# A change to a kernel

A Trainium2 kernel in raw Bass. Each change is traced through the code before it is run; then its result is given, and at the end why.

## The inputs

From the reference program:

~~~python
D_MODEL = 2048
BATCH = 1
SEQ = 256
DEPTH = 2
CHUNK = 64
EPS = 1e-6
NEG_INF = -1e30
RET_HEADS = 8
RET_DK = D_MODEL // 16
RET_DV = D_MODEL // 16
RET_QK = RET_HEADS * RET_DK
RET_WIDTH = RET_HEADS * RET_DV
ROPE_BASE = 10000.0
POOL_WIDTH = D_MODEL - RET_WIDTH
POOL_WINDOWS = (2, 4, 8, 16)
POOL_GROUPS = len(POOL_WINDOWS)
POOL_GROUP_DIM = POOL_WIDTH // POOL_GROUPS
ATTN_HEADS = 32
KV_HEADS = 4
HEAD_DIM = D_MODEL // ATTN_HEADS
WINDOW = 128
WINDOW_CHUNKS = WINDOW // CHUNK
D_FF = 4 * D_MODEL
EVEN_IN = 2 * RET_QK + 2 * RET_WIDTH + POOL_WIDTH
ODD_IN = (ATTN_HEADS + 2 * KV_HEADS) * HEAD_DIM
N_EVEN = (DEPTH + 1) // 2
N_ODD = DEPTH // 2
kernel_name = "hybrid_retention_pool_swa_trunk"
_drawn_inputs = setup_inputs
def setup_inputs(seed: int = 0) -> dict:
    key = jax.random.key(seed)
    ks = jax.random.split(key, 16)
    f32 = jnp.float32
    nrm = lambda k, shape, scale: (jax.random.normal(k, shape, f32) * scale)
    return {
        "x": nrm(ks[0], (BATCH, SEQ, D_MODEL), 1.0),
        "mix_norm": 1.0 + nrm(ks[1], (DEPTH, D_MODEL), 0.05),
        "mlp_norm": 1.0 + nrm(ks[2], (DEPTH, D_MODEL), 0.05),
        "w1": nrm(ks[3], (DEPTH, D_MODEL, D_FF), D_MODEL ** -0.5),
        "w2": nrm(ks[4], (DEPTH, D_FF, D_MODEL), D_FF ** -0.5),
        "rp_w_in": nrm(ks[5], (N_EVEN, D_MODEL, EVEN_IN), D_MODEL ** -0.5),
        "pool_w": nrm(ks[6], (N_EVEN, POOL_GROUPS, POOL_GROUP_DIM, POOL_GROUP_DIM), POOL_GROUP_DIM ** -0.5),
        "pool_scale": 1.0 + nrm(ks[7], (N_EVEN, POOL_WIDTH), 0.1),
        "rp_w_out": nrm(ks[8], (N_EVEN, D_MODEL, D_MODEL), D_MODEL ** -0.5),
        "attn_w_qkv": nrm(ks[9], (N_ODD, D_MODEL, ODD_IN), D_MODEL ** -0.5),
        "attn_b_qkv": nrm(ks[10], (N_ODD, ODD_IN), 0.02),
        "attn_sinks": nrm(ks[11], (N_ODD, ATTN_HEADS), 0.5),
        "attn_w_o": nrm(ks[12], (N_ODD, D_MODEL, D_MODEL), D_MODEL ** -0.5),
        "attn_b_o": nrm(ks[13], (N_ODD, D_MODEL), 0.02),
        "final_norm": 1.0 + nrm(ks[14], (D_MODEL,), 0.05),
    }
def setup_inputs(seed=0):
    import zlib
    import numpy as np
    out = dict(_drawn_inputs(seed))
    spreads = {}
    factors = {'attn_b_qkv': 5.333, 'attn_sinks': 8.0, 'attn_b_o': 4.639}
    for name, (base, spread) in spreads.items():
        noise = np.random.default_rng([zlib.crc32(name.encode()), seed]).standard_normal(out[name].shape)
        drawn = base * np.exp(spread * noise) if base else spread * noise
        out[name] = __import__('jax').numpy.asarray(drawn.astype(out[name].dtype))
    for name, factor in factors.items():
        out[name] = (out[name] * factor).astype(out[name].dtype)
    return out
~~~

## The kernel

This version passes the check below. Parts that the changes do not touch are left out, as marked.

~~~python
from contextlib import ExitStack
import numpy as np
import concourse.bass as bass
from concourse import mybir
F32 = mybir.dt.float32
F32R = mybir.dt.float32r
ACT = mybir.ActivationFunctionType
ALU = mybir.AluOpType
AX_X = mybir.AxisListType.X
P = 128
D = 2048
S = 256
EPS = 1e-6
NEG_INF = -1e30
TT = S // P
KT = D // P
COLS = 512
SLABS = 8
SK = KT // SLABS
RING = 4
G4 = D // COLS
CHUNK = 64
HEADS, DK = 8, 128
POOL_WINDOWS = (2, 4, 8, 16)
PG = 256
TAIL = POOL_WINDOWS[-1]
KV, HD = 4, 64
D_FF = 4 * D
N_IN = 10
N_OUT = N_IN
N_MLP0 = N_OUT + G4
N_QKV = N_MLP0 + 2 * D_FF // COLS
N_WO = N_QKV + 5
N_MLP1 = N_WO + G4
N_END = N_MLP1 + 2 * D_FF // COLS
IN_COLS = [0, 1024, 2048, 512, 1536, 2560, 4096, 4608, 3072, 3584]
IN_POSTS = [1, 2, 2, 3, 4, 4, 4, 4, 5, 6]
def posts(n):
    if isinstance(n, int) and n < N_IN:
        return IN_POSTS[n]
    return n - 3
T_IN, H_IN = 8, 8
T_OUT, H_OUT = T_IN + 20, H_IN + 6
# ... lines 44 to 48 left out
def build_program(nc, x, gains, w1, w2, w_in, pool_w, pool_gain, w_out, w_qkv, b_qkv, sink_cols, w_o, b_o,
                  final_gain, ident_c, rotary_c, decay_c, window_c, out):
    with ExitStack() as ctx:
        def sb(name, shape, dt=F32):
            return ctx.enter_context(nc.sbuf_tensor(name, shape, dt))
        def sem(name):
            return ctx.enter_context(nc.semaphore(name))
# ... lines 56 to 58 left out
        xs = sb("xs", [P, TT, D])
        a_hi = sb("a_hi", [P, KT, S], F32R)
        a_lo = sb("a_lo", [P, KT, S], F32R)
        b_hi = sb("b_hi", [P, KT, S], F32R)
        b_lo = sb("b_lo", [P, KT, S], F32R)
# ... lines 64 to 66 left out
        ident = sb("ident", [P, P])
        gain = sb("gain", [P, 4, KT])
        pool_g = sb("pool_g", [P, 8])
        sinks = sb("sinks", [P, 4 * KV])
        sumsq = sb("sumsq", [P, 5, TT * G4])
        meansq = sb("meansq", [P, 5, TT])
        rms = sb("rms", [P, 5, TT])
# ... lines 74 to 80 stand in the diff
            v = scratch[:, off[0]:off[0] + n]
            off[0] += n
            if len(shape) == 2:
                v = v.rearrange("p (a b) -> p a b", a=shape[0])
            if len(shape) == 3:
                v = v.rearrange("p (a b c) -> p a b c", a=shape[0], b=shape[1])
            return v
# ... lines 88 to 90 left out
        decay = part(HEADS, S)
        window = part(4, 2 * P + TAIL)
        pool_m = part(4, 2, PG)
        trig = part(TT, 2, DK // 2)
        r_p = part(2, S + P)
        diffT = part(4, S)
        rot = part(TT, 4, DK // 2)
        off[0] = 0
        bias = part(2560)
        bo = part(D)
# ... lines 101 to 107 stand in the diff
        tb = [ctx.enter_context(nc.psum_tensor(f"tb{i}", [P, COLS], F32)) for i in range(2)]
# ... lines 109 to 114 stand in the diff
        hi_done = sem("hi_done")
        lo_done = sem("lo_done")
        slab_done = sem("slab_done")
        evac_done = sem("evac_done")
        post_done = sem("post_done")
        t_full = sem("t_full")
        t_free = sem("t_free")
        op_hi = sem("op_hi")
        aux_full = sem("aux_full")
        aux_free = sem("aux_free")
        sumsq_done = sem("sumsq_done")
        mean_done = sem("mean_done")
        rms_done = sem("rms_done")
        rstd_done = sem("rstd_done")
        p_done = sem("p_done")
        p_used = sem("p_used")
        o_out = sem("o_out")
        o_centred = sem("o_centred")
        o_square = sem("o_square")
        o_var = sem("o_var")
        o_std = sem("o_std")
        e_in = sem("e_in")
# ... lines 137 to 143 stand in the diff
            return acc[:, bass.ds((n % 2) * (2 * COLS) + t * COLS, COLS)] if not isinstance(n, int) \
                else acc[:, (n % 2) * 2 * COLS + t * COLS:(n % 2) * 2 * COLS + (t + 1) * COLS]
        def cols(t, start, size):
            return t[:, :, start:start + size] if isinstance(start, int) else t[:, :, bass.ds(start, size)]
        def rows(t, start, size):
# ... lines 149 to 159 stand in the diff
                    rr = slice(r, r + SK * P) if isinstance(r, int) else bass.ds(r, SK * P)
                    cc = slice(col, col + COLS) if isinstance(col, int) else bass.ds(col, COLS)
                    sp.dma_start(raw[:, s, :, :],
                                 w[rr, cc].rearrange("(k p) c -> p k c", p=P)).then_inc(raw_in[s], 16)
            for n in range(N_IN):
# ... lines 165 to 167 left out
            def mlp(layer, n0):
                with sp.Fori(0, 4) as q:
                    with sp.Fori(0, G4) as g:
                        load(q * 8 + g + n0, w1[layer], 0, q * D + g * COLS)
                    with sp.Fori(0, G4) as g:
                        load(q * 8 + g + (n0 + 4), w2[layer], q * D, g * COLS)
            mlp(0, N_MLP0)
            load(N_QKV, w_qkv, 0, D)
            for g in range(G4):
                load(g + (N_QKV + 1), w_qkv, 0, g * COLS)
# ... lines 178 to 194 stand in the diff
            pool.wait_ge(mixer_in, 32)
            pool.wait_ge(rstd_done, 3)
            pool.wait_ge(t_free, T_QKV + 2)
            for t in range(TT):
                last = pool.tensor_tensor(xs[:, t, :], xs[:, t, :], bo, ALU.add)
            last.then_inc(bo_added, 1)
            pool.wait_ge(post_done, posts(N_WO - 1))
            pool.dma_start(fin_gain, final_gain.partition_broadcast(P)).then_inc(final_in, 16)
        @block.tensor
        def _(pe):
            def group(n, x_hi, x_lo, after, before={}):
                for s in range(SLABS):
                    if s in before:
                        before[s]()
                    if s == 0 and (not isinstance(n, int) or n >= 2):
                        pe.wait_ge(evac_done, n - 1)
                    pe.wait_ge(lo_done, SLABS * n + s + 1)
                    for k in range(SK):
                        kt = s * SK + k
                        for t in range(TT):
# ... lines 215 to 218 left out
                            mm = pe.matmul(acc_of(n, t), x_lo[:, kt, tok], hi, start=False, stop=(kt == KT - 1))
                    mm.then_inc(slab_done, 1)
                    if s in after:
                        after[s]()
            def transposes(T, src, ready, value):
                pe.wait_ge(ready, value)
                if not isinstance(T, int) or T > 0:
                    pe.wait_ge(t_free, T)
                for k in range(4):
                    for t in range(TT):
                        c = (k % 2) * S + t * P
                        mm = pe.transpose(tb[k // 2][:, c:c + P], src(k, t), ident[:])
                    if k % 2:
                        mm.then_inc(t_full, 1)
            def z_tile(k, t):
                return z[:, t, k * P:(k + 1) * P]
            def zr_tile(k, t):
# ... lines 236 to 245 stand in the diff
            def scores(h2, U, kq_ready):
                pe.wait_ge(t_free, kq_ready)
                if U:
# ... lines 249 to 254 left out
            def values(h2, Hd):
                for i in range(2):
# ... lines 257 to 262 left out
                    mm = pe.matmul(o[1], r_p[:, i, S:S + P], v[1], start=False, stop=True)
                    if h < 3:
                        mm.then_inc(p_used, 1)
# ... lines 266 to 277 left out
            def pooling(n, T, U):
                def differences():
                    pe.wait_ge(evac_done, n)
                    if U:
                        pe.wait_ge(aux_free, U)
                    for c in range(4):
# ... lines 284 to 288 left out
                        mm = pe.matmul(d[:, P:P + TAIL], z0, window[:, g, 2 * P:2 * P + TAIL],
                                       start=False, stop=True, skip_group_check=True)
                        if c % 2:
                            mm.then_inc(aux_full, 1)
                def mapped():
                    pe.wait_ge(aux_free, U + 2)
                    pe.wait_ge(t_free, T)
                    for a in range(2):
                        g = 2 * (n - 7) + a
                        for d in range(2):
                            for c in range(2):
                                mm = pe.matmul(tb[a][:, d * S:(d + 1) * S], pool_m[:, g, c, d * P:(d + 1) * P],
# ... lines 301 to 307 stand in the diff
                elif n in (3, 6):
                    after = retention(n, T, U, Hd)
                    T, U, Hd = T + 2, U + 4, Hd + 4
# ... lines 311 to 321 stand in the diff
            def wide(n0, x_hi, x_lo, T, n_ops):
                with pe.Fori(0, G4 - 1) as i:
                    group(i + (n0 + 1), x_hi, x_lo, z_post(i + (n0 + 1), i * 2 + T) if n_ops else {})
            group(N_OUT, b_hi, b_lo, z_post(N_OUT, T), need(T + 2))
            wide(N_OUT, b_hi, b_lo, T_OUT, 2)
            def mlp(n0, T0):
# ... lines 328 to 338 left out
                n1, T2 = n0 + 24, T1 + 24
# ... lines 340 to 342 left out
            n1, T = mlp(N_MLP0, T_OUT + 6)
# ... lines 344 to 347 left out
            def attention(n, g, T, U):
                def scores(two):
                    pe.wait_ge(aux_free, U + 2 * two)
                    for side in range(2):
                        rows_ = slice(side * HD, (side + 1) * HD)
                        for a in range(2):
                            for c in range(2):
# ... lines 355 to 357 left out
                                mm = pe.matmul(aux[side][:, o:o + P], a_qT[rows_, 4 * a + chunk, :],
                                               a_kT[rows_, g, win, :], start=True, stop=True)
                        mm.then_inc(aux_full, 1)
                def probs(two):
                    T1 = T + 2 + 3 * two
                    pe.wait_ge(t_free, T1)
# ... lines 364 to 370 stand in the diff
                    pe.wait_ge(t_free, T1)
                    for c in range(2):
                        chunk = 2 * two + c
                        win = (0, 0, 1, 2)[chunk]
                        o = tb[0].rearrange("p (k t) -> p k t", k=4)[:, :, c * CHUNK:(c + 1) * CHUNK]
                        for side in range(2):
                            v = v_pad[:, win * KV + g, (1 - side) * HD:(1 - side) * HD + P]
                            pr = probT[:, 4 * side:4 * side + 4, :].rearrange("p (a c) r -> p a c r", c=2)[:, :, c, :]
                            mm = pe.matmul(o, v, pr, start=(side == 0), stop=(side == 1))
                    mm.then_inc(t_full, 1)
                def run(*steps):
                    return lambda: [f(i) for f, i in steps]
                def queries():
                    transposes(T, z_tile, post_done, posts(n - 1))
# ... lines 385 to 401 stand in the diff
            wide(n1, b_hi, b_lo, T, 0)
        @block.scalar
        def _(act):
            def group(n, after):
                for s in range(SLABS):
                    act.wait_ge(raw_in[s], (n + 1) * 16)
                    if not isinstance(n, int) or n > 0 or s >= RING:
                        act.wait_ge(slab_done, SLABS * n + (s + 1 - RING))
                    act.copy(w_hi[:, s % RING, :, :], raw[:, s, :, :]).then_inc(hi_done, 1)
                    if s in after:
                        for f in after[s]:
                            f()
            def evac(n, func=ACT.Copy, norm=None):
                def run():
                    act.wait_ge(slab_done, SLABS * n)
                    if norm is not None:
                        act.wait_ge(rstd_done, norm + 1)
                    if not isinstance(n, int) or n >= 2:
                        act.wait_ge(post_done, posts(n - 2))
                    for t in range(TT):
                        s = 1.0 if norm is None else rstd[:, norm, t:t + 1]
                        last = act.activation(z[:, t, :], acc_of(n - 1, t), func, scale=s)
                    last.then_inc(evac_done, 1)
                return run
            def split(T, H, hi, kt, scales=None, halves=2):
                def run():
                    for b in range(halves):
# ... lines 429 to 431 left out
                        else:
                            for k in range(2):
                                last = act.activation(rows(hi, kt + 2 * b + k, 1), tb[b][:, k * S:(k + 1) * S]
                                                      .rearrange("p (k t) -> p k t", k=1), ACT.Identity,
                                                      scale=scales(2 * b + k))
                        last.then_inc(op_hi, 1)
                return run
            def squares(norm, g, src, ready, value):
                def run():
                    for t in range(TT):
                        act.drain()
                        if t == 0:
                            act.wait_ge(ready, value)
                        s = t * G4 + g
                        s = sumsq[:, norm, s:s + 1] if isinstance(s, int) else sumsq[:, norm, bass.ds(s, 1)]
                        last = act.activation(junk[:], src(t), ACT.Square, accum_out=s)
                    act.drain().then_inc(sumsq_done, 1)
                return run
            def root(norm):
                def run():
                    act.wait_ge(mean_done, norm + 1)
                    act.activation(rms[:, norm, :], meansq[:, norm, :], ACT.Sqrt).then_inc(rms_done, 1)
                return run
            def gain_of(layer, g):
                def one(k):
# ... lines 457 to 465 stand in the diff
                    for b in range(2):
                        act.wait_ge(t_full, T + b + 1)
                        act.copy(dst[:, 2 * b:2 * b + 2, :], tb[b].rearrange("p (k t) -> p k t", k=2)) \
                           .then_inc(t_free, 1)
                return run
            def results(T, half):
                def run():
                    act.wait_ge(t_full, T + 2)
                    for t in range(TT):
                        act.copy(r_o[:, t, half * COLS:(half + 1) * COLS], tb[t][:]).then_inc(t_free, 1)
                    act.drain().then_inc(o_out, 1)
                return run
            def deviations(half):
                def run():
                    act.wait_ge(o_centred, half + 1)
                    for t in range(TT):
                        last = act.activation(diffT[:, 2 * t:2 * t + 2, :].rearrange("p a b -> p (a b)"),
                                              r_o[:, t, half * COLS:(half + 1) * COLS], ACT.Square)
                    last.then_inc(o_square, 1)
                return run
            def o_root(half):
                def run():
                    act.wait_ge(o_var, half + 1)
                    act.activation(stat[:, 2, :], stat[:, 1, :], ACT.Sqrt).then_inc(o_std, 1)
                return run
            def differences(U):
                def run():
                    for b in range(2):
                        act.wait_ge(aux_full, U + b + 1)
                        act.copy(diffT[:, 2 * b:2 * b + 2, :], aux[b].rearrange("p (k t) -> p k t", k=2)) \
                           .then_inc(aux_free, 1)
                return run
            U = 0
# ... lines 499 to 510 stand in the diff
                elif n in (3, 6):
                    after = {2: [evac(n, ACT.Identity, 0)], 7: [results(T, n // 6)]}
                    T, U = T + 2, U + 4
                elif n in (7, 8):
                    after = {2: [evac(n, ACT.Identity, 0)], 4: [differences(U)],
# ... lines 516 to 519 left out
                    T, H, U = T + 2, H + 2, U + 2
# ... lines 521 to 566 left out
            def keys(T):
                def run():
                    for b in range(2):
                        act.wait_ge(t_full, T + b + 1)
                        src = tb[b].rearrange("p (g t) -> p g t", g=2)
                        dst = a_kT[:, 2 * b:2 * b + 2, :, :]
                        act.copy(dst[:, :, 0, :], src[:, :, 0:P])
                        act.copy(dst[:, :, 2, :], src[:, :, P:S])
                        act.copy(dst[:, :, 1, 0:CHUNK], src[:, :, 2 * CHUNK:3 * CHUNK])
                        act.copy(dst[:, :, 1, CHUNK:P], src[:, :, CHUNK:2 * CHUNK])
                        act.drain().then_inc(t_free, 1)
# ... lines 578 to 580 left out
            U = 0
            def attention(n, g, T, H, U):
                def queries():
                    for b in range(2):
                        act.wait_ge(t_full, T + b + 1)
                        act.mul(a_qT[:, 4 * b:4 * b + 4, :].rearrange("p c (k q) -> p k c q", k=2),
                                tb[b].rearrange("p (k c q) -> p k c q", k=2, c=4), HD ** -0.5).then_inc(t_free, 1)
# ... lines 588 to 594 stand in the diff
                        act.wait_ge(t_full, T + 2 + 3 * two + side + 1)
                        act.copy(probT[:, 4 * side:4 * side + 4, :], tb[side].rearrange("p (k t) -> p k t", k=4)) \
                           .then_inc(t_free, 1)
                def result(two):
# ... lines 599 to 611 stand in the diff
            with act.Fori(0, 3) as i:
                n = i + (n1 + 1)
                group(n, {2: [evac(n)], 3: [squares(4, i, lambda t: z[:, t, :], post_done, posts(n - 1))]})
# ... lines 615 to 620 stand in the diff
                for s in range(SLABS):
                    dve.wait_ge(hi_done, SLABS * n + (s + 1))
                    dve.tensor_tensor(w_lo[:, s % RING, :, :], raw[:, s, :, :],
                                      w_hi[:, s % RING, :, :].bitcast(F32), ALU.subtract).then_inc(lo_done, 1)
                    if s in after:
                        for f in after[s]:
                            f()
            def split(H, hi, lo, kt, scales=None):
                def run():
                    for b in range(2):
                        dve.wait_ge(op_hi, H + b + 1)
                        if scales is None:
                            last = dve.tensor_tensor(rows(lo, kt + 2 * b, 2), tb[b].rearrange("p (k t) -> p k t", k=2),
                                                     rows(hi, kt + 2 * b, 2).bitcast(F32), ALU.subtract)
                        else:
                            for k in range(2):
                                last = dve.scalar_tensor_tensor(
# ... lines 638 to 641 left out
                        last.then_inc(t_free, 1)
                return run
            def gain_of(layer, g):
                def one(k):
                    c = g * 4 + k
                    return gain[:, layer, c:c + 1] if isinstance(c, int) else gain[:, layer, bass.ds(c, 1)]
                return one
            def mean(norm):
                def run():
                    dve.wait_ge(sumsq_done, G4 * (norm + 1))
                    dve.tensor_reduce(meansq[:, norm, :], sumsq[:, norm, :].rearrange("p (t g) -> p t g", g=G4),
                                      AX_X, ALU.add)
                    dve.drain()
                    dve.tensor_scalar(meansq[:, norm, :], meansq[:, norm, :], 1.0 / D, EPS, ALU.mult, ALU.add) \
                       .then_inc(mean_done, 1)
                return run
            def inverse(norm):
                def run():
# ... lines 660 to 668 stand in the diff
                    dve.wait_ge(evac_done, n)
                    half = DK // 2
                    src = [z[:].rearrange("p t (h d) -> p t h d", h=4)[:, :, :, i * half:(i + 1) * half] for i in (0, 1)]
                    dst = [zr[:].rearrange("p t (h d) -> p t h d", h=4)[:, :, :, i * half:(i + 1) * half] for i in (0, 1)]
# ... lines 673 to 682 left out
                    dve.drain().then_inc(post_done, 1)
# ... lines 684 to 702 left out
                def run():
                    o = heads_of(half)
                    dve.wait_ge(o_out, half + 1)
                    dve.tensor_reduce(per_head(0), o, AX_X, ALU.add)
                    dve.drain()
                    dve.tensor_scalar(stat[:, 0, :], stat[:, 0, :], 1.0 / DK, None, ALU.mult)
                    dve.drain()
                    dve.tensor_tensor(o, o, per_head(0).unsqueeze(3).broadcast_to([P, TT, 4, DK]), ALU.subtract) \
                       .then_inc(o_centred, 1)
                return run
            def variance(half):
                def run():
                    dve.wait_ge(o_square, half + 1)
                    sq = diffT.rearrange("p (t a) (h d) -> p t a h d", t=TT, h=2)
                    dve.tensor_reduce(stat[:, 1, :], diffT.rearrange("p a (h d) -> p (a h) d", h=2), AX_X, ALU.add)
                    dve.drain()
                    dve.tensor_scalar(stat[:, 1, :], stat[:, 1, :], 1.0 / DK, EPS, ALU.mult, ALU.add) \
                       .then_inc(o_var, 1)
                return run
            def scale(half):
                def run():
                    o = heads_of(half)
                    dve.wait_ge(o_std, half + 1)
                    dve.reciprocal(stat[:, 3, :], stat[:, 2, :])
                    dve.drain()
                    dve.tensor_tensor(o, o, per_head(3).unsqueeze(3).broadcast_to([P, TT, 4, DK]), ALU.mult)
                return run
            def gate(n, half):
                def run():
                    dve.wait_ge(evac_done, n)
                    dve.drain()
                    dve.tensor_tensor(z[:], z[:], r_o[:, :, half * COLS:(half + 1) * COLS], ALU.mult) \
                       .then_inc(post_done, 1)
                return run
            U = 0
# ... lines 738 to 746 stand in the diff
                        after[7] = [scale(0)]
                elif n in (3, 6):
                    after = {3: [decays(n // 6, 0, U)], 5: [decays(n // 6, 1, U + 2)]}
                    U += 4
# ... lines 751 to 763 left out
            def x_add(n, g, keep):
                def run():
                    dve.wait_ge(evac_done, n)
                    xg = cols(xs, g * COLS, COLS)
                    add = dve.tensor_tensor(xg, xg, z[:], ALU.add)
                    if not keep:
                        add.then_inc(post_done, 1)
                        return
                    dve.drain()
                    dve.tensor_copy(z[:], xg).then_inc(post_done, 1)
                return run
# ... lines 775 to 820 left out
            def keys_values():
                dve.wait_ge(evac_done, N_QKV + 1)
# ... lines 823 to 830 left out
                for win, t, lo, hi in ((0, 0, 0, P), (2, 1, 0, P), (1, 1, 0, CHUNK), (1, 0, CHUNK, P)):
                    v = z[lo:hi, t, 256:512].rearrange("p (g d) -> p g d", g=KV)
                    last = dve.tensor_tensor(v_pad[lo:hi, win * KV:(win + 1) * KV, HD:2 * HD], v, vb[lo:hi], ALU.add)
                dve.drain().then_inc(post_done, 1)
            group(N_QKV + 1, {2: [keys_values]})
            def attention(n, g, H, U):
                def queries():
                    dve.wait_ge(evac_done, n)
                    b = bias[:, g * COLS:(g + 1) * COLS].unsqueeze(1).broadcast_to([P, TT, COLS])
                    dve.tensor_tensor(z[:], z[:], b, ALU.add).then_inc(post_done, 1)
                def softmax(two):
# ... lines 842 to 848 stand in the diff
                        dve.wait_ge(aux_full, 12 + u + 1)
                        if two == 0:
                            dve.memset(s4.rearrange("p (a c) l -> p a c l", c=2)[:, :, 0, CHUNK:P], NEG_INF)
# ... lines 852 to 856 left out
                        dve.tensor_tensor(e[:, :, P:P + 1].rearrange("p (a c) l -> p a (c l)", a=2), sink, m22, ALU.subtract)
                        dve.tensor_tensor(e[:, :, 0:P], s4, m.unsqueeze(2).broadcast_to([P, 4, P]), ALU.subtract) \
                           .then_inc(aux_free, 1)
# ... lines 860 to 866 stand in the diff
                        dve.drain()
                        dve.reciprocal(inv, total)
                        dve.drain()
                        dve.tensor_tensor(e[:, :, 0:P], e[:, :, 0:P], inv.unsqueeze(2).broadcast_to([P, 4, P]),
                                          ALU.mult).then_inc(e_prob, 1)
                def result(two):
                    dve.wait_ge(op_hi, H + two + 1)
# ... lines 874 to 900 stand in the diff
    ang = np.arange(S, dtype=np.float32)[:, None] * inv_freq[None, :]
    t = np.stack([np.cos(ang), np.sin(ang)], axis=1)
    return np.ascontiguousarray(t.reshape(TT, P, 2, half).transpose(1, 0, 2, 3).astype(np.float32))
def decay_table():
# ... lines 905 to 907 left out
    later = g ** (P + i - j)
# ... lines 909 to 926 left out
    gains = np.ascontiguousarray(norms.reshape(4, KT, P).transpose(2, 0, 1))
# ... lines 928 to 945 left out
~~~

## The check

Each version is built for the chip and then run in the instruction-level simulator with its race detector on. The run must end, and the outputs must be finite and agree with the reference within bounds. A version can fail by a data race, a semaphore race, a deadlock, NaN or inf, wrong values, a read of memory that it has not written, or a refusal by the build. The simulator fills memory that was never written with NaN and refuses most reads of bytes that still belong to an earlier tile.

## Change 1, to the kernel above

~~~diff
--- before.py
+++ after.py
@@ -74,7 +74,7 @@
         rstd = sb("rstd", [P, 5, TT])
         stat = sb("stat", [P, 4, 8])
         soft = sb("soft", [P, 2, 4, 4])
-        scratch = sb("scratch", [P, 12352])
+        scratch = sb("scratch", [P, 12560])
         off = [0]
         def part(*shape):
             n = int(np.prod(shape))
@@ -101,7 +101,7 @@
         a_kT = part(KV, 3, P)
         v_pad = part(3 * KV, 3 * HD)
         a_qT = part(2 * 4, P)
-        e_buf = part(2 * 4, P + 1)
+        e_buf = part(4 * 4, P + 1)
         probT = part(2 * 4, P)
         fin_gain = bias[:, 0:D]
         acc = ctx.enter_context(nc.psum_tensor("acc", [P, 4 * COLS], F32))
@@ -109,6 +109,7 @@
         aux = [ctx.enter_context(nc.psum_tensor(f"aux{i}", [P, COLS], F32)) for i in range(2)]
         raw_in = [sem(f"raw_in{i}") for i in range(SLABS)]
         x_in = [sem(f"x_in{i}") for i in range(G4)]
+        first_in = sem("first_in")
         const_in = sem("const_in")
         mixer_in = sem("mixer_in")
         final_in = sem("final_in")
@@ -137,7 +138,8 @@
         e_exp = sem("e_exp")
         e_prob = sem("e_prob")
         bo_added = sem("bo_added")
-        out_ready = sem("out_ready")
+        out_ready0 = sem("out_ready0")
+        out_ready1 = sem("out_ready1")
         out_sent = sem("out_sent")
         block = ctx.enter_context(nc.Block())
         def acc_of(n, t):
@@ -149,11 +151,11 @@
             return t[:, start:start + size, :] if isinstance(start, int) else t[:, bass.ds(start, size), :]
         @block.sync
         def _(sp):
-            for g in range(G4):
-                sp.dma_start(xs[:, :, g * COLS:(g + 1) * COLS],
-                             x[:, g * COLS:(g + 1) * COLS].rearrange("(t p) c -> p t c", p=P)).then_inc(x_in[g], 16)
             def load(n, w, row, col, turn=0):
                 for s in range(SLABS):
+                    if isinstance(n, int) and n == 0 and s % 2 == 0:
+                        c = slice(s // 2 * COLS, (s // 2 + 1) * COLS)
+                        sp.dma_start(xs[:, :, c], x[:, c].rearrange("(t p) c -> p t c", p=P)).then_inc(x_in[s // 2], 16)
                     if not isinstance(n, int) or n >= 1:
                         sp.wait_ge(lo_done, SLABS * (n - 1) + s + 1)
                     r = row + (s + turn) % SLABS * SK * P
@@ -178,17 +180,18 @@
             for g in range(G4):
                 load(g + N_WO, w_o, 0, g * COLS)
             mlp(1, N_MLP1)
-            for t in range(TT):
-                sp.wait_ge(out_ready, t + 1)
-                sp.dma_start(out[t * P:(t + 1) * P, :], xs[:, t, :]).then_inc(out_sent, 16)
-            sp.wait_ge(out_sent, 16 * TT)
+            for h in range(2):
+                c = slice(h * (D // 2), (h + 1) * (D // 2))
+                for t, ready in enumerate((out_ready0, out_ready1)):
+                    sp.wait_ge(ready, h + 1)
+                    sp.dma_start(out[t * P:(t + 1) * P, c], xs[:, t, c]).then_inc(out_sent, 16)
+            sp.wait_ge(out_sent, 16 * 4)
         @block.gpsimd
         def _(pool):
-            for dst, src in ((ident[:], ident_c), (gain[:], gains), (trig, rotary_c), (decay, decay_c),
+            for dst, src in ((trig, rotary_c), (decay, decay_c),
                              (window, window_c), (pool_g[:], pool_gain), (sinks[:], sink_cols)):
                 pool.dma_start(dst, src).then_inc(const_in, 16)
-            pool.dma_start(pool_m, pool_w.rearrange("g (c p) d -> p g c d", p=P)
-                           .rearrange("p g c d -> p g c d")).then_inc(const_in, 16)
+            pool.dma_start(pool_m, pool_w.rearrange("g (c p) d -> p g c d", p=P)).then_inc(const_in, 16)
             pool.wait_ge(slab_done, SLABS * (N_OUT + 1))
             pool.dma_start(bias, b_qkv.partition_broadcast(P)).then_inc(mixer_in, 16)
             pool.dma_start(bo, b_o.partition_broadcast(P)).then_inc(mixer_in, 16)
@@ -236,10 +239,14 @@
                 return zr[:, t, k * P:(k + 1) * P]
             def z_post(n, T):
                 return {1: lambda: transposes(T, z_tile, post_done, posts(n - 1))}
-            pe.wait_ge(const_in, 16 * 8)
-            for j in range(G4):
-                transposes(2 * j, lambda k, t: xs[:, t, (4 * j + k) * P:(4 * j + k + 1) * P], x_in[j], 16)
-            pe.wait_ge(t_free, T_IN)
+            def x_quarter(j):
+                return lambda: transposes(2 * j, lambda k, t: xs[:, t, (4 * j + k) * P:(4 * j + k + 1) * P], x_in[j], 16)
+            def x_split(j):
+                return lambda: pe.wait_ge(t_free, 2 * j + 2)
+            pe.wait_ge(first_in, 32)
+            x_quarter(0)()
+            group(0, a_hi, a_lo, {2 * j - 2: x_quarter(j) for j in range(1, G4)}, {2 * j: x_split(j) for j in range(G4)})
+            pe.wait_ge(const_in, 16 * 6)
             T, U, Hd = T_IN, 0, 0
             def rot_post(n, T):
                 return {2: lambda: transposes(T, zr_tile, post_done, posts(n - 1))}
@@ -301,7 +308,7 @@
                                                diffT[:, 2 * a + c, :], start=(c == 0), stop=(c == 1))
                         mm.then_inc(t_full, 1)
                 return {1: differences, 3: mapped}
-            for n in range(N_IN):
+            for n in range(1, N_IN):
                 if n in (1, 2, 4, 5):
                     after = rot_post(n, T)
                     T += 2
@@ -311,11 +318,9 @@
                 elif n in (7, 8):
                     after = pooling(n, T, U)
                     T, U = T + 2, U + 2
-                elif n == 9:
+                else:
                     after = z_post(n, T)
                     T += 2
-                else:
-                    after = {}
                 group(n, a_hi, a_lo, after)
             def need(T):
                 return {6: lambda: pe.wait_ge(t_free, T)}
@@ -364,7 +369,7 @@
                     for side in range(2):
                         pe.wait_ge(e_prob, U + 2 * two + side + 1 - U_ATT)
                         for i in range(4):
-                            mm = pe.transpose(tb[side][:, i * P:(i + 1) * P], e_buf[:, 4 * side + i, 0:P], ident[:])
+                            mm = pe.transpose(tb[side][:, i * P:(i + 1) * P], e_buf[:, 8 * two + 4 * side + i, 0:P], ident[:])
                         mm.then_inc(t_full, 1)
                 def values(two):
                     T1 = T + 4 + 3 * two
@@ -385,17 +390,24 @@
                 def scores0():
                     pe.wait_ge(t_free, T + 2)
                     scores(0)
-                return {1: queries, 2: scores0, 3: run((probs, 0), (scores, 1)), 4: run((values, 0)),
-                        5: run((probs, 1), (values, 1))}
+                if n == N_WO:
+                    return {1: [queries], 2: [scores0], 3: [run((scores, 1))], 4: [run((probs, 0))],
+                            5: [run((values, 0), (probs, 1), (values, 1))]}, {}
+                return {1: [queries], 2: [scores0], 4: [run((scores, 1))], 6: [run((probs, 0))], 7: [run((values, 0))]}, \
+                    {0: [run((probs, 1))], 1: [run((values, 1))]}
             group(N_QKV + 1, a_hi, a_lo, {2: lambda: transposes(T, zr_tile, post_done, posts(N_QKV))})
             T += 2
             U = U_ATT = 12
+            late = {}
             for g in range(KV):
                 n = N_QKV + 2 + g
+                steps, later = attention(n, g, T, U)
+                after = {s: (lambda fs: lambda: [f() for f in fs])(late.get(s, []) + steps.get(s, [])) for s in range(SLABS)}
+                late = later
                 if n < N_WO:
-                    group(n, a_hi, a_lo, attention(n, g, T, U))
+                    group(n, a_hi, a_lo, after)
                 else:
-                    group(n, b_hi, b_lo, attention(n, g, T, U), need(T + 8))
+                    group(n, b_hi, b_lo, after, need(T + 8))
                 T, U = T + 8, U + 4
             wide(N_WO, b_hi, b_lo, T, 2)
             n1, T = mlp(N_MLP1, T + 6)
@@ -457,9 +469,10 @@
                     c = g * 4 + k
                     return gain[:, layer, c:c + 1] if isinstance(c, int) else gain[:, layer, bass.ds(c, 1)]
                 return one
-            act.wait_ge(const_in, 16 * 8)
-            for j in range(G4):
-                split(2 * j, 2 * j, a_hi, 4 * j, gain_of(0, j))()
+            act.dma_start(ident[:], ident_c).then_inc(first_in, 16)
+            act.dma_start(gain[:], gains).then_inc(first_in, 16)
+            act.wait_ge(first_in, 32)
+            split(0, 0, a_hi, 0, gain_of(0, 0))()
             T, H = T_IN, H_IN
             def copies(T, dst):
                 def run():
@@ -499,12 +512,15 @@
             for n in range(N_IN):
                 after = {}
                 if n == 0:
-                    after = {s: [squares(0, s, lambda t, s=s: xs[:, t, s * COLS:(s + 1) * COLS], x_in[s], 16)]
-                             for s in range(G4)}
-                    after[6] = [root(0)]
+                    after = {2 * j - 1: [split(2 * j, 2 * j, a_hi, 4 * j, gain_of(0, j))] for j in range(1, G4)}
+                    for g, slot in enumerate((4, 6, 6, 7)):
+                        after[slot] = after.get(slot, []) + [
+                            squares(0, g, lambda t, g=g: xs[:, t, g * COLS:(g + 1) * COLS], x_in[g], 16)]
                 elif n in (1, 2, 4, 5):
                     after = {2: [evac(n, ACT.Identity, 0)], 5: [copies(T, r_qT if n in (1, 4) else r_kT)]}
                     T += 2
+                    if n == 1:
+                        after[0] = [root(0)]
                     if n == 4:
                         after[3] = [deviations(0)]
                         after[6] = [o_root(0)]
@@ -588,7 +604,7 @@
                 def exps(two):
                     for side in range(2):
                         act.wait_ge(e_in, U + 2 * two + side + 1)
-                        e = e_buf[:, 4 * side:4 * side + 4, :]
+                        e = e_buf[:, 8 * two + 4 * side:8 * two + 4 * side + 4, :]
                         act.activation(e, e, ACT.Exp).then_inc(e_exp, 1)
                 def probs(two):
                     for side in range(2):
@@ -599,13 +615,19 @@
                     act.wait_ge(t_full, T + 4 + 3 * two + 1)
                     act.copy(b_hi[:, 4 * g:4 * g + 4, two * P:(two + 1) * P],
                              tb[0].rearrange("p (k t) -> p k t", k=4)).then_inc(op_hi, 1)
-                return {2: [evac(n, ACT.Identity, 2)], 3: [queries], 4: [lambda: exps(0)],
-                        5: [lambda: probs(0), lambda: exps(1)], 6: [lambda: result(0)],
-                        7: [lambda: probs(1), lambda: result(1)]}
+                first, last = [lambda: exps(0)], [lambda: probs(1)]
+                second, half = [lambda: exps(1)], [lambda: result(0)]
+                if n == N_WO:
+                    return {2: [evac(n, ACT.Identity, 2)], 3: [queries], 4: first, 5: second + [lambda: probs(0)],
+                            6: half, 7: last + [lambda: result(1)]}, {}
+                return {2: [evac(n, ACT.Identity, 2)], 3: [queries], 4: first, 6: second, 7: [lambda: probs(0)]}, \
+                    {0: half, 1: last, 2: [lambda: result(1)]}
+            late = {}
             for g in range(KV):
                 n = N_QKV + 2 + g
-                group(n, attention(n, g, T, H, U))
-                T, H, U = T + 8, H + 2, U + 4
+                steps, later = attention(n, g, T, H, U)
+                group(n, {s: late.get(s, []) + steps.get(s, []) for s in range(SLABS)})
+                T, H, U, late = T + 8, H + 2, U + 4, later
             x_posts(N_WO, 3, 3, T, H)
             T, H = T + 6, H + 6
             n1, T, H = mlp(N_MLP1, 3, 3, 4, T, H)
@@ -615,6 +637,10 @@
             evac(N_END)()
             squares(4, 3, lambda t: z[:, t, :], post_done, posts(N_END - 1))()
             root(4)()
+            act.wait_ge(rstd_done, 5)
+            for h in range(2):
+                c = slice(h * (D // 2), (h + 1) * (D // 2))
+                act.activation(xs[:, 1, c], xs[:, 1, c], ACT.Copy, scale=rstd[:, 4, 1:2]).then_inc(out_ready1, 1)
         @block.vector
         def _(dve):
             def group(n, after):
@@ -660,9 +686,8 @@
                     dve.wait_ge(rms_done, norm + 1)
                     dve.reciprocal(rstd[:, norm, :], rms[:, norm, :]).then_inc(rstd_done, 1)
                 return run
-            dve.wait_ge(const_in, 16 * 8)
-            for j in range(G4):
-                split(2 * j, a_hi, a_lo, 4 * j, gain_of(0, j))()
+            dve.wait_ge(first_in, 32)
+            split(0, a_hi, a_lo, 0, gain_of(0, 0))()
             H = H_IN
             def rotate(n):
                 def run():
@@ -738,9 +763,12 @@
             for n in range(N_IN):
                 after = {}
                 if n == 0:
-                    after = {5: [mean(0)], 7: [inverse(0)]}
+                    after = {2 * j - 1: [split(2 * j, a_hi, a_lo, 4 * j, gain_of(0, j))] for j in range(1, G4)}
                 elif n in (1, 2, 4, 5):
                     after = {2: [rotate(n)]}
+                    if n == 1:
+                        after[0] = [mean(0), lambda: dve.wait_ge(const_in, 16 * 6)]
+                        after[1] = [inverse(0)]
                     if n == 4:
                         after[1] = [centre(0)]
                         after[4] = [variance(0)]
@@ -842,7 +870,7 @@
                     for side in range(2):
                         u = U + 2 * two + side
                         s4 = aux[side].rearrange("p (k l) -> p k l", k=4)
-                        e = e_buf[:, 4 * side:4 * side + 4, :]
+                        e = e_buf[:, 8 * two + 4 * side:8 * two + 4 * side + 4, :]
                         sink = sinks[:, 4 * g + 2 * side:4 * g + 2 * side + 2].unsqueeze(2).broadcast_to([P, 2, 2])
                         top, m = soft[:, side, 0, :], soft[:, side, 1, :]
                         m22 = m.rearrange("p (a c) -> p a c", a=2)
@@ -860,7 +888,7 @@
                         dve.drain().then_inc(e_in, 1)
                     for side in range(2):
                         u = U + 2 * two + side
-                        e = e_buf[:, 4 * side:4 * side + 4, :]
+                        e = e_buf[:, 8 * two + 4 * side:8 * two + 4 * side + 4, :]
                         total, inv = soft[:, side, 2, :], soft[:, side, 3, :]
                         dve.wait_ge(e_exp, u + 1)
                         dve.tensor_reduce(total, e, AX_X, ALU.add)
@@ -874,27 +902,40 @@
                     tok = slice(two * P, (two + 1) * P)
                     dve.tensor_tensor(b_lo[:, 4 * g:4 * g + 4, tok], tb[0].rearrange("p (k t) -> p k t", k=4),
                                       b_hi[:, 4 * g:4 * g + 4, tok].bitcast(F32), ALU.subtract).then_inc(t_free, 1)
-                return {2: [queries], 4: [lambda: softmax(0)], 5: [lambda: softmax(1)], 6: [lambda: result(0)],
-                        7: [lambda: result(1)]}
-            U = 0
+                if n == N_WO:
+                    return {2: [queries], 4: [lambda: softmax(0)], 5: [lambda: softmax(1)],
+                            6: [lambda: result(0)], 7: [lambda: result(1)]}, {}
+                return {2: [queries], 4: [lambda: softmax(0)], 6: [lambda: softmax(1)]}, \
+                    {0: [lambda: result(0)], 2: [lambda: result(1)]}
+            U, late = 0, {}
             for g in range(KV):
                 n = N_QKV + 2 + g
-                group(n, attention(n, g, H, U))
-                H, U = H + 2, U + 4
+                steps, later = attention(n, g, H, U)
+                group(n, {s: late.get(s, []) + steps.get(s, []) for s in range(SLABS)})
+                H, U, late = H + 2, U + 4, later
             dve.wait_ge(bo_added, 1)
             x_posts(N_WO, 3, H)
             H += 6
             n1, H = mlp(N_MLP1, 3, 3, H)
+            dve.wait_ge(final_in, 16)
+            def x_final(n, g):
+                def run():
+                    dve.wait_ge(evac_done, n)
+                    xg = cols(xs, g * COLS, COLS)
+                    dve.tensor_tensor(z[:], z[:], xg, ALU.add).then_inc(post_done, 1)
+                    dve.wait_ge(post_done, posts(n - 1))
+                    fg = fin_gain[:, bass.ds(g * COLS, COLS)] if not isinstance(g, int) else fin_gain[:, g * COLS:]
+                    dve.tensor_tensor(xg, z[:], fg.unsqueeze(1).broadcast_to([P, TT, COLS]), ALU.mult)
+                return run
             with dve.Fori(0, 3) as i:
-                group(i + (n1 + 1), {2: [x_add(i + (n1 + 1), i, True)]})
-            x_add(N_END, 3, True)()
+                group(i + (n1 + 1), {2: [x_final(i + (n1 + 1), i)]})
+            x_final(N_END, 3)()
             mean(4)()
             inverse(4)()
             dve.drain()
-            dve.wait_ge(final_in, 16)
-            for t in range(TT):
-                dve.scalar_tensor_tensor(out=xs[:, t, :], in0=xs[:, t, :], scalar=rstd[:, 4, t:t + 1],
-                                         in1=fin_gain, op0=ALU.mult, op1=ALU.mult).then_inc(out_ready, 1)
+            for h in range(2):
+                c = slice(h * (D // 2), (h + 1) * (D // 2))
+                dve.tensor_scalar(xs[:, 0, c], xs[:, 0, c], rstd[:, 4, 0:1], None, ALU.mult).then_inc(out_ready0, 1)
 def rotary_table():
     half = DK // 2
     inv_freq = (np.float32(10000.0) ** (-np.arange(half, dtype=np.float32) / np.float32(half))).astype(np.float32)
~~~

### Trace

1. Hunks in order.
- scratch grows 12352 to 12560; `e_buf` becomes `part(4 * 4, P + 1)`.
- New semaphores `first_in`, `out_ready0`, `out_ready1`.
- SP: x quarters are issued inside load 0; the output goes as four half-row DMAs.
- Pool: `ident` and `gain` leave the list, `const_in` totals six DMAs.
- PE: x transposes move into group 0 (`tb`, `t_free`, `a_hi`/`a_lo`); the loop starts at 1.
- PE attention: `e_buf` is indexed by `8 * two`; steps move later, some into the next group through `late`.
- ACT: issues the `ident` and `gain` DMAs; splits, squares and `root(0)` move; attention is retimed; at the end it scales row 1 of `xs`.
- DVE: splits, `mean(0)`, `inverse(0)` move; attention is retimed; `x_final` replaces the final `x_add`; it scales row 0.

2. Space. Second layout: 2560 + 2048 + 1536 + 2304 + 1024 + 2064 + 1024 = 12560, exactly the new size. `e_buf` is 9472 to 11536, `probT` 11536 to 12560. Growth is 832 bytes per partition. Printed tensors sum to 16384 (`xs`) + 65536 (`a_*`, `b_*`) + 50240 (scratch) + about 1400. The declarations of `raw`, `w_hi`, `w_lo`, `z` and `zr` are left out; from their indices they would be 32768 + 32768 + 8192. That gives about 207300, against about 212992 usable per the Trainium skill's SBUF page; 512 words of `junk` would still fit. The exact total cannot be formed.

3. Does the shifted overlay meet live data? New `e_buf` and `probT` cover the end of `trig`, and `r_p`, `diffT` and `rot`, all of the even mixer. Their last readers precede N_OUT, and the attention writes sit behind many `slab_done`, `evac_done` and `aux_full` waits. No live overlap.

4. Constants. `first_in` reaches 32 from two DMAs and every wait asks for 32, so a partial count cannot pass. Pool issues 5 + 1 = 6 DMAs; PE waits 96 before group 1, DVE in group 1 after slab 0, before `rotate` reads `trig` at slab 2. ACT loses its `const_in` wait. Could it read `pool_g` early? Its pooled results come behind `t_full` raised by PE, which already waited 96. Ordered.

5. Group 0 by hand. PE: `x_quarter(0)`, wait t_free 2, slab 0, quarter 1 (needs x_in[1], t_free 2), slab 1, wait 4, slab 2, quarter 2, slab 3, wait 6, slab 4, quarter 3, slab 5, wait 8, slabs 6 and 7. Slab s reads kt 2s and 2s+1; quarter j fills kt 4j to 4j+3, slabs 2j and 2j+1. ACT splits after s = 1, 3, 5. Its s = 4 copy waits slab_done 1 and s = 5 waits 2; slab 1 needs only quarter 0. Split(6) after s = 5 needs t_full 8, after PE slab 4, which needs split(4) after s = 3. s = 7 waits slab_done 4. DVE follows `op_hi`. No cycle, and no operand is read before `t_free` covers it.

6. Norm 0. Squares run at slots 4, 6, 6, 7, giving sumsq_done 4. In group 1, ACT copies slab 0 and waits in `root(0)` for mean_done 1; DVE sees hi_done 9, writes lo, runs `mean(0)`. ACT then copies slab 1, so DVE reaches `inverse(0)` after slab 1. `evac(1)` at ACT slab 2 finds rstd_done 1. This closes.

7. Attention counts for one g below 3. t_full: queries T+1, T+2; probs0 T+3, T+4; values0 T+5; probs1 T+6, T+7; values1 T+8. PE's order (slab 1, 6, 7, next 0, next 1) keeps it. Each stage waits t_free T, T+2, T+4, T+5, T+7. Increments are 2 (queries), 2 (probs0), 1 (DVE result0), 2 (probs1), 1 (result1): 8. Each stage waits for all earlier ones, so no wait is filled by another stage.

8. Can the carried steps deadlock? In the next group PE after slab 1 runs `values(1)`, then `queries`, waiting t_free T+8. That comes from DVE `result(1)` after slab 2, behind ACT `result(1)` after slab 2. ACT slab 2 waits slab_done 8n-1 only, already met. Late lists precede the new steps, so `result(1)` runs before `evac(n)` and DVE `queries`; post_done then rises and PE continues. In slab 0, `probs(1)` needs result(0), which ACT and DVE run after slab 0. No cycle.

9. Last head group, n = N_WO. PE slab 3 `scores(1)` needs aux_free from DVE after slab 4; ACT's slab 4 needs slab_done 8n+1. After slab 5 PE needs ACT probs(0) (slab 5), DVE result(0) (slab 6; ACT waits slab_done 8n+3), ACT probs(1) (slab 7; 8n+4). All are met with PE standing after slab 5. `need(T + 8)` before slab 6 is met by result(1) after slab 7. Head group 2's late columns, kt 8 to 11, feed slabs 4 and 5; PE waited t_free T after slab 1.

10. Reuse. `softmax(1)` of the next g writes `e_buf` half 1 only after aux_full of its own scores(1), later on PE than probs(1). probT: ACT probs(1) waits t_full T+6, raised by PE after values(0); the Trainium skill's TensorE page says matmuls complete in order. `scores(1)` waits both aux_free increments before overwriting either aux bank.

11. `x_final`. `z = z + xg` increments post_done to posts(n-1); DVE waits that value, then multiplies z by the gain into `xg`. ACT also reads z for squares: two reads. Could `evac(n+1)` overwrite z during the multiply, since post_done is already enough? It also waits slab_done 8(n+1), which needs lo_done 8n+8, from DVE slab 7, queued after the multiply; the Trainium skill's PSUM and DVE pages give strict FIFO with the pipe emptied between ops. The last `evac(N_END)` has the same chain. `final_in` is waited before the loop, and g = 3 slices 1536 to 2048.

12. Tail. `mean(4)` contains a drain, so `xs` writes are complete before rstd_done 5. DVE drains before row 0; ACT waits 5 and touches row 1. (x·gain)·rstd equals the old product. SP waits each semaphore at 1 then 2, and 64 matches four DMAs. Is `ACT.Copy` with a `[P, 1]` scale legal, where earlier code used Identity? The Trainium skill's ScalarE page allows pointer scale; it names no ban for Copy. Some doubt stays with the builder.

13. Weighing: no cycle, ambiguous count or unordered access follows from the printed lines. The riskiest new access is the gain multiply's read of z after post_done has been given, closed by `act.wait_ge(slab_done, SLABS * n)` through `lo_done`. The forecast is a pass, with small doubt on the Copy scale and the space total.

Verdict before the run: it passes the check (chance of passing: 84 in 100).

### Result

The version passed the check.

## Why change 1 passed

A near version failed with a data race:

~~~text
RaceCondition: Single-core race (core 0)
WRITE(scratch) without proper synchronization with prior op READ(scratch) which is PE instruction #5077, but this WRITE is only synchronized with PE instructions through #5048.
Prior Instruction I-3911 :  PE Matmult wait:S[e_prob]>=1 out=[dt.float32@tb0_set:[[512, 128], [1, 128]]] in=[dt.float32@ident_set:[[128, 128], [1, 128]], dt.float32@scratch_set+9472:[[12352, 128], [1, 128]]] start_tensor_calc=True stop_tensor_calc=True is_transpose=True tile_size=(128, 128) tile_position=(0, 0) 
[cut]
~~~

From that version to this one:

~~~diff
--- before.py
+++ after.py
@@ -75,5 +75,5 @@
         stat = sb("stat", [P, 4, 8])
         soft = sb("soft", [P, 2, 4, 4])
-        scratch = sb("scratch", [P, 12352])
+        scratch = sb("scratch", [P, 12560])
         off = [0]
         def part(*shape):
@@ -102,5 +102,5 @@
         v_pad = part(3 * KV, 3 * HD)
         a_qT = part(2 * 4, P)
-        e_buf = part(2 * 4, P + 1)
+        e_buf = part(4 * 4, P + 1)
         probT = part(2 * 4, P)
         fin_gain = bias[:, 0:D]
@@ -370,5 +370,5 @@
                         pe.wait_ge(e_prob, U + 2 * two + side + 1 - U_ATT)
                         for i in range(4):
-                            mm = pe.transpose(tb[side][:, i * P:(i + 1) * P], e_buf[:, 4 * side + i, 0:P], ident[:])
+                            mm = pe.transpose(tb[side][:, i * P:(i + 1) * P], e_buf[:, 8 * two + 4 * side + i, 0:P], ident[:])
                         mm.then_inc(t_full, 1)
                 def values(two):
@@ -605,5 +605,5 @@
                     for side in range(2):
                         act.wait_ge(e_in, U + 2 * two + side + 1)
-                        e = e_buf[:, 4 * side:4 * side + 4, :]
+                        e = e_buf[:, 8 * two + 4 * side:8 * two + 4 * side + 4, :]
                         act.activation(e, e, ACT.Exp).then_inc(e_exp, 1)
                 def probs(two):
@@ -871,5 +871,5 @@
                         u = U + 2 * two + side
                         s4 = aux[side].rearrange("p (k l) -> p k l", k=4)
-                        e = e_buf[:, 4 * side:4 * side + 4, :]
+                        e = e_buf[:, 8 * two + 4 * side:8 * two + 4 * side + 4, :]
                         sink = sinks[:, 4 * g + 2 * side:4 * g + 2 * side + 2].unsqueeze(2).broadcast_to([P, 2, 2])
                         top, m = soft[:, side, 0, :], soft[:, side, 1, :]
@@ -889,5 +889,5 @@
                     for side in range(2):
                         u = U + 2 * two + side
-                        e = e_buf[:, 4 * side:4 * side + 4, :]
+                        e = e_buf[:, 8 * two + 4 * side:8 * two + 4 * side + 4, :]
                         total, inv = soft[:, side, 2, :], soft[:, side, 3, :]
                         dve.wait_ge(e_exp, u + 1)
~~~

The weakest place is `e_buf` between the two halves of a head group. In groups before `N_WO`, PE now runs `scores(1)` after slab 4 and `probs(0)` after slab 6; in `N_WO` they follow slabs 3 and 4. `softmax(1)` on DVE waits for `aux_full` from `scores(1)`, so that wait does not cover the later `probs(0)` transposes. The old kernel ran `run((probs, 0), (scores, 1))`, and there the same wait covered them.

This version gives each half its own rows: `e_buf = part(4 * 4, P + 1)`, indexed by `8 * two + 4 * side`. Half 0 is written again by the next head group's `softmax(0)`, behind that group's `scores(0)`. Half 1 is written again behind its next `scores(1)`. Each of those matmuls follows the reads of the same half on PE.

The near version lacked the `8 * two` term. Its message names a read at `scratch+9472`, the start of `e_buf` (2560 + 2048 + 1536 + 2304 + 1024), by a transpose waiting `e_prob` >= 1: `probs(0)` of the first head group. The write is ordered only with PE through #5048, not #5077. The writer is cut; likely it is `softmax(1)`. The rule, that a rewrite needs a wait covering another engine's last read, comes from the message. The pass settles nothing about the chip.

The trace in hindsight. The forecast was right. Step 10 comes nearest: it closes half 1 of `e_buf` and both aux banks. It leaves out the pair that the near version broke, `softmax(1)` against `probs(0)`, and the next rewrite of half 0; step 1 lists the `8 * two` index without saying what it prevents. Step 13 ranks the gain multiply's read of z as "The riskiest new access". That is a judgement rather than a claim that the run refutes, but the near version shows that the reuse of `e_buf` deserved that place. Step 11 says too much in "strict FIFO with the pipe emptied between ops": the DVE page also says that a next op that is not held starts earlier. Step 12's "equals the old product" holds only up to rounding, since the order of the two multiplications has changed.

The recounts hold: 12560 words, 832 bytes, the `t_free` waits of step 7, and `slab_done` 8n-1, 8n+1, 8n+3 and 8n+4. Steps 2 and 3 rest partly on left-out declarations. The result settles step 12's doubt over `ACT.Copy` with a pointer scale, and step 2's over space, for build and simulator.

To carry over. When a change moves a producer's step ahead of another engine's last read of a shared buffer, check that the wait guarding the next write still covers that read, or that the two uses have separate rows.
